# A change to a kernel

A Trainium2 kernel in raw Bass. Each change is traced through the code before it is run; then its result is given, and at the end why.

## The inputs

From the reference program:

~~~python
D_MODEL = 1024
BATCH = 1
SEQ = 512
DEPTH = 1
HEAD_DIM = 64
RWKV_WIDTH = D_MODEL // 2
RWKV_HEADS = RWKV_WIDTH // HEAD_DIM
ATTN_WIDTH = D_MODEL - RWKV_WIDTH
ATTN_HEADS = ATTN_WIDTH // HEAD_DIM
MIX_WIDTH = RWKV_WIDTH + ATTN_WIDTH
DECAY_RANK = 64
ICLR_RANK = 64
GATE_RANK = 128
RWKV_SPLITS = (RWKV_WIDTH, 2 * RWKV_WIDTH, 3 * RWKV_WIDTH, 3 * RWKV_WIDTH + DECAY_RANK, 3 * RWKV_WIDTH + DECAY_RANK + ICLR_RANK)
RWKV_COLS = 3 * RWKV_WIDTH + DECAY_RANK + ICLR_RANK + GATE_RANK
IN_COLS = RWKV_COLS + 3 * ATTN_WIDTH
DILATED_PATTERNS = ((128, 1), (512, 4), (2048, 16))
ROPE_THETA = 10000.0
PEER_HEADS = 8
PEER_N_KEYS = 128
PEER_N_EXPERTS = PEER_N_KEYS * PEER_N_KEYS
PEER_QUERY_DIM = 256
PEER_SUBKEY_DIM = PEER_QUERY_DIM // 2
PEER_TOPK = 16
PEER_TOKEN_BLOCK = 128
RMS_EPS = 1e-6
GN_EPS = 64e-5
kernel_name = 'hybrid_rwkv7_dilated_attn_peer'
_drawn_inputs = setup_inputs
def setup_inputs(seed: int = 0) -> dict:
    key = jax.random.key(seed)
    ks = jax.random.split(key, 22)
    L, D = DEPTH, D_MODEL
    f32 = jnp.float32
    def nrm(k, shape, scale):
        return jax.random.normal(k, shape, f32) * scale
    return {
        'x': nrm(ks[0], (BATCH, SEQ, D), 1.0),
        'norm_mix': 1.0 + nrm(ks[1], (L, D), 0.02),
        'w_in': nrm(ks[2], (L, D, IN_COLS), D ** -0.5),
        'rwkv_mu': jax.random.uniform(ks[3], (L, RWKV_COLS), f32),
        'rwkv_w0': jax.random.uniform(ks[4], (L, RWKV_WIDTH), f32, -6.0, -1.0),
        'rwkv_w_up': nrm(ks[5], (L, DECAY_RANK, RWKV_WIDTH), 0.1),
        'rwkv_a0': nrm(ks[6], (L, RWKV_WIDTH), 0.1),
        'rwkv_a_up': nrm(ks[7], (L, ICLR_RANK, RWKV_WIDTH), 0.5 * ICLR_RANK ** -0.5),
        'rwkv_g_up': nrm(ks[8], (L, GATE_RANK, RWKV_WIDTH), GATE_RANK ** -0.5),
        'rwkv_k_k': 0.85 + nrm(ks[9], (L, RWKV_WIDTH), 0.02),
        'rwkv_k_a': 1.0 + nrm(ks[10], (L, RWKV_WIDTH), 0.02),
        'rwkv_r_k': nrm(ks[11], (L, RWKV_HEADS, HEAD_DIM), 0.1),
        'rwkv_gn_w': 1.0 + nrm(ks[12], (L, RWKV_WIDTH), 0.02),
        'rwkv_gn_b': nrm(ks[13], (L, RWKV_WIDTH), 0.02),
        'w_out': nrm(ks[14], (L, MIX_WIDTH, D), MIX_WIDTH ** -0.5),
        'norm_ffn': 1.0 + nrm(ks[15], (L, D), 0.02),
        'peer_w_q': nrm(ks[16], (L, D, PEER_HEADS * PEER_QUERY_DIM), D ** -0.5),
        'peer_sub_keys': nrm(ks[17], (L, 2, PEER_N_KEYS, PEER_SUBKEY_DIM), PEER_SUBKEY_DIM ** -0.5),
        'peer_u': nrm(ks[18], (L, PEER_N_EXPERTS, D), D ** -0.5),
        'peer_v': nrm(ks[19], (L, PEER_N_EXPERTS, D), 0.5),
        'norm_final': 1.0 + nrm(ks[20], (D,), 0.02),
    }
def setup_inputs(seed=0):
    import zlib
    import numpy as np
    out = dict(_drawn_inputs(seed))
    spreads = {}
    factors = {}
    for name, (base, spread) in spreads.items():
        noise = np.random.default_rng([zlib.crc32(name.encode()), seed]).standard_normal(out[name].shape)
        drawn = base * np.exp(spread * noise) if base else spread * noise
        out[name] = jnp.asarray(drawn.astype(out[name].dtype))
    for name, factor in factors.items():
        out[name] = (out[name] * factor).astype(out[name].dtype)
    return out
~~~

## The kernel

This version passes the check below. Parts that the changes do not touch are left out, as marked.

~~~python
from contextlib import ExitStack
import concourse.bass as bass
import concourse.mybir as mybir
import numpy as np
F32 = mybir.dt.float32
F32R = mybir.dt.float32r
U32 = mybir.dt.uint32
ALU = mybir.AluOpType
ACT = mybir.ActivationFunctionType
AX = mybir.AxisListType.X
P = 128
D = 1024
# ... lines 13 to 15 left out
HD = 64
HP = 4
NHD = 2 * HP
C = 64
NCH = T // C
NRW = 14
NQK = 8
NV = 4
NWIN = NRW + NQK + NV
# ... lines 25 to 58 left out
def build_constants():
# ... lines 60 to 76 left out
        m = 1 << level
        put(f"level{level}", (s // (2 * m) == t // (2 * m)) & (s // m % 2 == 0) & (t // m % 2 == 1))
    put("eye", s == t)
    put("level0_t", (s // 2 == t // 2) & (s < t))
    put("block_ones", (r[:, None] // HD == r[None, :] // HD))
    put("ones", np.ones((P, P)))
    for j in range(HP):
        head = 2 * j + r // HD
        put(f"to_head{j}", head[:, None] == r[None, :] % (2 * HP))
        put(f"from_head{j}", r[:, None] == head[None, :])
    inv_freq = np.float32(10000.0) ** (-np.arange(0, HD, 2, dtype=np.float32) / np.float32(HD))
    ang = np.arange(T, dtype=np.float32)[None, :] * inv_freq[r % (HD // 2)][:, None]
    put("cos", np.cos(ang))
    put("sin", np.sin(ang) * np.where(r % HD < HD // 2, -1.0, 1.0)[:, None])
    cols = []
    for delta in range(TT - 1, -1, -1):
        dist = delta * P + r[:, None] - r[None, :]
        n = ((dist >= 0) & (dist <= 128)).astype(int)
        n += (dist >= 0) & (dist % 4 == 0)
        n += (dist >= 0) & (dist % 16 == 0)
        cols.append(np.where(n > 0, np.log(np.maximum(n, 1)), -1e30))
    put("attn_bias", np.concatenate(cols, axis=1))
    put("keep", np.tile((np.arange(T) % C != 0), (P, 1)))
    return np.concatenate(parts, axis=1)
build_constants()
NCONST = max(b for _, b in CONST_COLS.values())
NKEEP = CONST_COLS["row_starts"][1]
NSCAN = CONST_COLS["level0_t"][1]
PARAM_COLS = {}
_at = 0
for _name, _n in (("g_mix", KT), ("mu", NRW), ("w0", HP), ("a0", HP), ("k_k", HP), ("k_a", HP), ("r_k", HP),
                  ("gn_w", HP), ("gn_b", HP), ("g_ffn", KT)):
    PARAM_COLS[_name] = (_at, _at + _n)
    _at += _n
NPARAM = _at
class Steps:
    def __init__(self, eng, own, counts):
        self.eng, self.own, self.counts, self.last = eng, own, counts, None
    def do(self, ins, signal=None):
        sem = self.own if signal is None else signal
        ins.then_inc(sem, 1)
        self.counts[sem.name] = self.counts.get(sem.name, 0) + 1
        self.last = (sem, self.counts[sem.name])
    def settle(self):
        self.eng.wait_ge(*self.last)
class Shared:
    pass
def next_stage(nc, S):
    for s in S.cleared:
        nc.release_semaphore(s)
    for s in S.stage:
        nc.gpsimd.sem_clear(s)
    S.cleared, S.stage = S.stage, []
def bc(ap, axis, n):
    ap = ap.unsqueeze(axis)
    shape = list(ap.shape)
    shape[axis] = n
    return ap.to_broadcast(shape)
def three_pass(nc, out, w_hi, w_lo, m_hi, m_lo, first, last):
    nc.tensor.matmul(out, w_hi, m_hi, start=first, stop=False)
    nc.tensor.matmul(out, w_hi, m_lo, start=False, stop=False)
    return nc.tensor.matmul(out, w_lo, m_hi, start=False, stop=last)
def stay_warm(nc, S, bank, n):
    for _ in range(n):
        nc.tensor.matmul(S.ps[:, bank, 0:P], S.const("ident"), S.const("ident"), start=True, stop=True)
def project_and_attend(nc, S, dram):
    sem = S.sem
    with ExitStack() as ctx:
        def sb(name, shape, dt=F32):
            return ctx.enter_context(nc.sbuf_tensor(name, shape, dt))
        NS = HP * TT
        xt = sb("x_t", [P, KT, T])
        sq = S.qk
        rstd = sb("x_rstd", [P, T])
        rstd_col = sb("x_rstd_col", [P, TT])
        xn_hi = sb("xn_hi", [P, KT, T], F32R)
        xn_lo = sb("xn_lo", [P, KT, T], F32R)
        raw = sb("win_raw", [P, RAW, D])
        w_hi = sb("win_hi", [P, SPL, D], F32R)
        w_lo = sb("win_lo", [P, SPL, D], F32R)
# ... lines 157 to 163 stand in the diff
        bias = over_x[:, R3 * 2 * T:R3 * 2 * T + T]
        small = over_x[:, (R3 * 2 + 1) * T:]
        mx, nmx, den, rden, nrm, to_head = (small[:, i * 2 * NS:(i + 1) * 2 * NS] for i in range(6))
        to_head = to_head.rearrange("p (j h) -> p j h", j=HP)
        ksq = over_x[:, 0:HP * T].rearrange("p (j t) -> p j t", j=HP)
        sums = over_x[0:NHD, HP * T:HP * T + T]
        a = CONST_COLS["cos"][0] - NSCAN
        probs = (S.gate[:, 1:3, :].rearrange("p a t -> p (a t)"), S.consts[:, a:a + 2 * T])
        pt = [x.rearrange("p (e j q) -> p e j q", e=2, j=TT) for x in probs]
        K, V, WA = S.zm[:, 4:8, :], S.zm[:, 8:12, :], S.zm[:, 12, :]
        NZ1 = 9
        NV0 = NZ1
        NQ0 = NV0 + NV
        NF0 = NQ0 + NQK
        EARLY_Z = list(range(4, 13))
        LATE_Z = [13, 0, 1, 2, 3]
        ORDER = (EARLY_Z + [NRW + NQK + i for i in range(NV)] +
                 [NRW + (i // 2 if i % 2 == 0 else HP + i // 2) for i in range(NQK)] + LATE_Z)
        NFILL = len(LATE_Z)
        UNITS = (8, 4, 2, 3, 2, 2, 3, 2, 2, 3, 2, 2, 3, 2)
        FILLED = [sum(UNITS[:i + 1]) // KT for i in range(len(UNITS))]
        AHEAD = 6
        SUM_AT = 4
        s_param, s_const, s_rest = sem("p_param"), sem("p_const"), sem("p_rest")
        s_rot, s_sin = [sem(f"p_rot{i}") for i in range(2)], sem("p_sin")
        s_sum = sem("p_sum")
        s_x = [sem(f"p_x{k}") for k in range(KT)]
        s_first = [sem(f"p_first{e}") for e in range(2)]
        s_raw = [sem(f"p_raw{i}") for i in range(RAW)]
        s_sq, s_ms, s_mean, s_rstd = sem("p_sq"), sem("p_ms"), sem("p_mean"), sem("p_rstd")
        s_xhi, s_xlo, s_col, s_colc = sem("p_xhi"), sem("p_xlo"), sem("p_col"), sem("p_colc")
        s_hi, s_lo, s_mm, s_out, s_zero = (sem("p_hi"), sem("p_lo"), sem("p_mm"), sem("p_out"),
                                           sem("p_zero"))
        s_z, s_vtok, s_roped = sem("p_z"), sem("p_vtok"), sem("p_roped")
        s_warm, s_hi_half, s_lo_half = sem("p_warm"), sem("p_hi_half"), sem("p_lo_half")
        s_sc, s_bias, s_neg, s_exp, s_prob = sem("a_sc"), sem("a_bias"), sem("a_neg"), sem("a_exp"), sem("a_prob")
        s_tr, s_pt, s_val, s_mix, s_wide = sem("a_tr"), sem("a_pt"), sem("a_val"), sem("a_mix"), sem("a_wide")
        s_vtr, s_vt, s_sums, s_rows, s_sumt = (sem("a_vtr"), sem("a_vt"), sem("a_sum"), sem("a_rows"),
                                               sem("a_sumt"))
        s_ksq, s_ssum, s_nrm, s_inv, s_invt, s_kki = (sem("a_ksq"), sem("a_ssum"), sem("a_nrm"), sem("a_inv"),
                                                      sem("a_invt"), sem("a_kki"))
        NWARM = 15
        halves = [slice(e * D // 2, (e + 1) * D // 2) for e in range(2)]
        block = ctx.enter_context(nc.Block())
        def z_bank(n):
            if n >= NF0:
                return 4 + (n - NF0) % 2
            return (0, 1, 2, 4, 5, 6)[n] if n < AHEAD else n % 3
        def taken(n):
            return n + 1 if n < NZ1 else n - NV + 1
        def bank_free(n):
            if n < AHEAD:
                return 0
            if n < NZ1:
                return n - 5
            if n < NQ0 + 3:
                return NZ1
            if n < NF0:
                return taken(n - 3)
            return taken(n - 2) if n >= NF0 + 2 else 0
        def qk_row(x):
            return x // 2 if x % 2 == 0 else HP + x // 2
        def halves_of_heads():
            return [(a * HD + e * HD // 2, a * HD + (1 - e) * HD // 2) for a in range(2) for e in range(2)]
        def turned_v(j, part):
            cp, hd = divmod(part, 2)
            turned = S.ps[:, 3, :].rearrange("p (q c) -> p q c", c=P)
            return (S.v_chunk[hd * C:(hd + 1) * C, :, j, :].rearrange("p (q e) i -> p q e i", e=2)[:, :, cp, :],
                    turned[cp * C:(cp + 1) * C, :, hd * HD:(hd + 1) * HD])
        def at(i):
            p, t = divmod(i, TT)
            return p, TT - 1 - t
        def width(i):
            return (at(i)[1] + 1) * P
        def both(x, i):
            return x[:, 2 * i:2 * i + 2]
        @block.sync
        def _(sp):
            def swap(x):
                sp.wait_ge(s_out, taken(NQ0 + x))
# ... lines 244 to 250 stand in the diff
                    sp.wait_ge(s_lo, n - RAW + 1)
                if n:
                    sp.dma_start(raw[:, n % RAW, :], dram["win_t"][ORDER[n]]).then_inc(s_raw[n % RAW], 16)
                else:
                    for k in range(KT):
                        sp.dma_start(xt[:, k, :], dram["x_t"][k]).then_inc(s_x[k], 16)
                if NQ0 + 4 <= n < NF0 + 4:
                    swap(n - NQ0 - 4)
                if n == 1:
                    sp.dma_start(S.consts_late[:, :], dram["consts"][:, 0:NKEEP]).then_inc(s_const, 16)
                    sp.dma_start(S.consts[:, :], dram["consts"][:, NSCAN:]).then_inc(s_const, 16)
                    sp.dma_start(S.consts_scan[:, :], dram["consts"][:, NKEEP:NSCAN]).then_inc(s_const, 16)
                if n == 3:
                    sp.dma_start(S.up[:, :, :], dram["up"]).then_inc(s_rest, 16)
                    sp.dma_start(S.g_final[:, :], dram["g_final"]).then_inc(s_rest, 16)
        @block.gpsimd
        def _(pool):
            st = Steps(pool, S.own_pool, S.counts)
            st.do(pool.memset(zb[:, :, 0:1], 0.0), s_zero)
            for k in range(1, KT):
                pool.wait_ge(s_sq, k + 1)
                if k > 1:
                    pool.wait_ge(s_sum, k - 1)
                st.do(pool.tensor_tensor(sq[:, 0, :], sq[:, 0, :], sq[:, k, :], ALU.add), s_sum)
            pool.wait_ge(s_const, 48)
            pool.wait_ge(s_xlo, KT)
            for j in range(HP):
                pool.wait_ge(s_z, j + 1)
                st.do(pool.tensor_scalar(to_head[:, j, :], S.const(f"to_head{j}")[:, 0:NHD], S.param("k_k", j),
                                         S.param("k_k", j), ALU.mult, ALU.mult), s_ksq)
                st.do(pool.tensor_tensor(ksq[:, j, :], K[:, j, :], K[:, j, :], ALU.mult), s_ksq)
        @block.scalar
        def _(act):
            st = Steps(act, S.own_act, S.counts)
            act.dma_start(S.params[:, :], dram["params"]).then_inc(s_param, 16)
            for e in range(2):
                act.dma_start(raw[:, 0, halves[e]], dram["win_t"][ORDER[0]][:, halves[e]]).then_inc(s_first[e], 16)
            def high_x(k):
                act.wait_ge(s_x[k], 16)
                st.do(act.activation(xn_hi[:, k, :], xt[:, k, :], ACT.Copy, scale=S.param("g_mix", k)), s_xhi)
            def high_first(e):
                act.wait_ge(s_first[e], 16)
                st.do(act.activation(w_hi[:, 0, halves[e]], raw[:, 0, halves[e]], ACT.Copy), (s_hi_half, s_hi)[e])
            def high(n):
                act.wait_ge(s_raw[n % RAW], 16 * ((n - (n % RAW == 0)) // RAW + 1))
                if n >= SPL:
                    act.wait_ge(s_mm, n - SPL + 1)
                st.do(act.activation(w_hi[:, n % SPL, :], raw[:, n % RAW, :], ACT.Copy), s_hi)
            def exps(i):
                act.wait_ge(s_neg, i + 1)
                for e in range(2):
                    n = 2 * i + e
                    st.do(act.activation(sm[:, i % R3, e, 0:width(i)], sm[:, i % R3, e, 0:width(i)], ACT.Exp,
                                         bias=nmx[:, n:n + 1], accum_out=den[:, n:n + 1]), s_exp)
            def take(i):
                t = at(i)[1]
                act.wait_ge(s_tr, i + 1)
                if i >= 2:
                    act.wait_ge(s_val, i - 1)
                st.do(act.activation(pt[i % 2][:, :, 0:t + 1, :],
                                     S.ps[:, 2:4, 0:width(i)].rearrange("p e (j q) -> p e j q", q=P), ACT.Copy),
                      s_pt)
            def pair(p):
                act.wait_ge(s_val, TT * (p + 1))
                st.do(act.activation(S.mixed[:, HP + p, :], S.ps[:, 6 + p % 2, :], ACT.Copy), s_mix)
            act.wait_ge(s_param, 16)
            for k in range(KT):
                high_x(k)
                if k in (0, 2):
                    high_first(k // 2)
            for n in range(1, NF0 + 3):
                high(n)
                if n == 1:
                    for k in range(KT):
                        st.do(act.activation(sq[:, k, :], xt[:, k, :], ACT.Square), s_sq)
                if n == SUM_AT + 1:
                    act.wait_ge(s_mean, 2)
                    st.do(act.activation(rstd[:, :], rstd[:, :], ACT.Sqrt), s_rstd)
                if n == NQ0 + 1:
                    act.wait_ge(s_z, NZ1)
                    st.do(act.activation(WA[0:HD, :], WA[0:HD, :], ACT.Tanh))
                if n == NQ0 + 2:
                    act.wait_ge(s_mm, NQ0)
                    act.wait_ge(s_colc, 1)
                    for t in range(TT):
                        st.do(act.activation(S.v_tok[:, t, :], S.ps[:, 4 + t, :], ACT.Copy,
                                             scale=rstd_col[:, t:t + 1]), s_vtok)
                if NQ0 + 2 <= n < NQ0 + 2 + HP:
                    j = n - NQ0 - 2
                    act.wait_ge(s_vtr, j + 1)
                    for part in range(4):
                        st.do(act.activation(*turned_v(j, part), ACT.Copy), s_vt)
            act.wait_ge(s_rest, 32)
            act.wait_ge(s_sums, 1)
            st.do(act.activation(nrm[:, :], nrm[:, :], ACT.Sqrt), s_nrm)
            for i in range(NS + 3):
                if i < NS:
                    exps(i)
                if i >= 2 and i - 2 < NS:
                    take(i - 2)
                if i >= TT + 3 and (i - 3) % TT == 0:
                    pair((i - 3) // TT - 1)
                for f in range(3, NFILL):
                    if i == FILLED.index(f - 2) + 1:
                        high(NF0 + f)
            pair(HP - 1)
        @block.vector
        def _(dve):
            st = Steps(dve, S.own_dve, S.counts)
            v = nc.vector
            def inverse_rms():
                dve.wait_ge(s_ms, 1)
                st.do(v.tensor_scalar(rstd[:, :], S.ps[:, 3, :], 1.0 / D, RMS_EPS, ALU.mult, ALU.add), s_mean)
                st.settle()
                st.do(v.reciprocal(rstd[:, :], rstd[:, :]), s_mean)
                dve.wait_ge(s_rstd, 1)
            def take(n):
                dve.wait_ge(s_mm, n + 1)
                if NQ0 <= n < NF0:
                    st.do(v.tensor_tensor(S.qk[:, qk_row(n - NQ0), :], S.ps[:, z_bank(n), :], rstd[:, :], ALU.mult),
                          s_out)
                    return
                z, z_prev = zb[:, n % 2, 1:T + 1], zb[:, n % 2, 0:T]
                row = ORDER[n]
                if n == 0:
                    dve.wait_ge(s_zero, 1)
                else:
                    st.settle()
                st.do(v.tensor_tensor(z, S.ps[:, z_bank(n), :], rstd[:, :], ALU.mult), s_out)
                st.settle()
                st.do(v.tensor_tensor(zd[:, n % 2, :], z_prev, z, ALU.subtract))
                st.settle()
                st.do(v.scalar_tensor_tensor(S.zm[:, row, :], zd[:, n % 2, :], S.param("mu", row), z, ALU.mult,
                                             ALU.add), s_z)
# ... lines 385 to 391 stand in the diff
            def low_x(k):
                dve.wait_ge(s_xhi, k + 1)
                st.do(v.scalar_tensor_tensor(xn_lo[:, k, :], xt[:, k, :], S.param("g_mix", k),
                                             xn_hi[:, k, :].bitcast(F32), ALU.mult, ALU.subtract), s_xlo)
            def low_first(e):
                dve.wait_ge((s_hi_half, s_hi)[e], 1)
                st.do(v.tensor_tensor(w_lo[:, 0, halves[e]], raw[:, 0, halves[e]],
                                      w_hi[:, 0, halves[e]].bitcast(F32), ALU.subtract), (s_lo_half, s_lo)[e])
            def low(n):
                dve.wait_ge(s_hi, n + 1)
                st.do(v.tensor_tensor(w_lo[:, n % SPL, :], raw[:, n % RAW, :], w_hi[:, n % SPL, :].bitcast(F32),
                                      ALU.subtract), s_lo)
            def taken_after(n):
                if n in (5, 6, 7, 8):
                    return ((1, 2), (3,), (4, 5), (6, 7))[n - 5]
                return (n - 1,) if n == NZ1 or NQ0 < n <= NF0 else ()
            st.do(v.memset(zd[:, 0, 0:P], 0.0), s_warm)
            for k in range(KT):
# ... lines 410 to 416 stand in the diff
                    st.do(v.tensor_scalar(bias, S.const("attn_bias"), HD ** 0.5, None, ALU.mult), s_wide)
                if n == NF0 - 2:
                    dve.wait_ge(s_ssum, 1)
                    st.do(v.tensor_copy(sums, S.ps[0:NHD, 3, :]), s_rows)
                if n == NF0:
                    dve.wait_ge(s_sumt, 1)
                    st.do(v.tensor_copy(nrm[:, :], S.ps[:, 3, 0:TT * NHD]), s_sums)
                if n == SUM_AT:
                    inverse_rms()
                    take(0)
                for m in taken_after(n):
                    take(m)
                if n == SUM_AT + 4:
# ... lines 430 to 436 stand in the diff
                w = i - 1
                if i < NS:
                    n, t = width(i), at(i)[1]
                    if i >= R3:
                        dve.wait_ge(s_tr, i - R3 + 1)
                    for e in range(2):
                        dve.wait_ge(s_sc, 2 * i + e + 1)
                        st.do(v.tensor_tensor_reduce(sm[:, i % R3, e, 0:n], S.ps[:, e, 0:n],
                                                     bias[:, (TT - 1 - t) * P:], HD ** -0.5, LOWEST, ALU.add, ALU.max,
# ... lines 446 to 451 stand in the diff
                    st.settle()
                    for e in range(2):
                        x = sm[:, w % R3, e, 0:width(w)]
                        st.do(v.tensor_scalar(x, x, rden[:, 2 * w + e:2 * w + e + 1], None, ALU.mult), s_prob)
                if i == 2:
                    dve.wait_ge(s_nrm, 1)
                    st.do(v.tensor_scalar(nrm[:, :], nrm[:, :], 1e-12, None, ALU.max))
                    st.settle()
                    st.do(v.reciprocal(nrm[:, :], nrm[:, :]), s_inv)
# ... lines 461 to 466 stand in the diff
                    if f >= 3 and i == FILLED.index(f - 2) + 2:
                        low(NF0 + f)
        @block.tensor
        def _(pe):
            def tile_k(n, k):
                w = slice(k * P, (k + 1) * P)
                return three_pass(nc, S.ps[:, z_bank(n), :], w_hi[:, n % SPL, w], w_lo[:, n % SPL, w],
                                  xn_hi[:, k, :], xn_lo[:, k, :], k == 0, k == KT - 1)
            def square_sum():
                pe.wait_ge(s_const, 48)
                pe.wait_ge(s_sum, KT - 1)
                nc.tensor.matmul(S.ps[:, 3, :], S.const("ones"), sq[:, 0, :], start=True, stop=True).then_inc(s_ms, 1)
            def inverse_rms_by_token():
                pe.wait_ge(s_rstd, 1)
                for t in range(TT):
                    last = nc.tensor.transpose(S.ps[:, 3, t * P:(t + 1) * P], rstd[:, t * P:(t + 1) * P],
                                               S.const("ident"))
                last.then_inc(s_col, 1)
            def turn_v(j):
                pe.wait_ge(*((s_vt, 4 * j) if j else (s_colc, 1)))
                pe.wait_ge(s_z, HP + j + 1)
                for q in range(TT):
                    last = nc.tensor.transpose(S.ps[:, 3, q * P:(q + 1) * P], V[:, j, q * P:(q + 1) * P],
                                               S.const("ident"))
                last.then_inc(s_vtr, 1)
            def key_square_sums():
                pe.wait_ge(s_ksq, 2 * HP)
                pe.wait_ge(s_vt, 4 * HP)
                for j in range(HP):
                    last = nc.tensor.matmul(S.ps[0:NHD, 3, :], to_head[:, j, :], ksq[:, j, :], start=j == 0,
                                            stop=j == HP - 1)
                last.then_inc(s_ssum, 1)
            def turn_sums():
                pe.wait_ge(s_rows, 1)
                for q in range(TT):
                    last = nc.tensor.transpose(S.ps[:, 3, q * NHD:(q + 1) * NHD], sums[:, q * P:(q + 1) * P],
                                               S.const("ident")[0:NHD, 0:NHD])
                last.then_inc(s_sumt, 1)
            def turn_norms():
                pe.wait_ge(s_inv, 1)
                pe.wait_ge(s_vtok, TT)
                for q in range(TT):
                    last = nc.tensor.transpose(S.ps[0:NHD, 7, q * P:(q + 1) * P], nrm[:, q * NHD:(q + 1) * NHD],
                                               S.const("ident"))
                last.then_inc(s_invt, 1)
            def scores(i):
                p, t = at(i)
                if t == TT - 1:
# ... lines 515 to 521 stand in the diff
                pe.wait_ge(s_prob, 2 * (i + 1))
                pe.wait_ge(*((s_pt, i) if i else (s_sums, 1)))
                for e in range(2):
                    for j in range(at(i)[1] + 1):
                        last = nc.tensor.transpose(S.ps[:, 2 + e, j * P:(j + 1) * P],
                                                   sm[:, i % R3, e, j * P:(j + 1) * P], S.const("ident"))
                last.then_inc(s_tr, 1)
            def values(i):
                p, t = at(i)
                pe.wait_ge(s_pt, i + 1)
                if t == TT - 1:
                    if p == 0:
                        pe.wait_ge(s_vtok, TT)
                    elif p == 1:
                        pe.wait_ge(s_kki, 1)
                    else:
                        pe.wait_ge(s_mix, p - 1)
                for j in range(t + 1):
                    for e in range(2):
                        h = 2 * p + e
                        last = nc.tensor.matmul(S.ps[HD * e:HD * e + HD, 6 + p % 2, t * P:(t + 1) * P],
                                                S.v_tok[:, j, h * HD:(h + 1) * HD], pt[i % 2][:, e, j, :],
                                                start=j == 0, stop=j == t)
                last.then_inc(s_val, 1)
            pe.wait_ge(s_warm, 1)
            for i in range(NWARM):
                nc.tensor.matmul(S.ps[:, 7, 0:P], zd[:, 0, 0:P], zd[:, 0, 0:P], start=True, stop=True)
            for n in range(NF0):
                if n == SUM_AT + 3:
                    inverse_rms_by_token()
                if NQ0 <= n < NQ0 + HP:
                    turn_v(n - NQ0)
                if n == NQ0 + HP:
                    key_square_sums()
                if n == NF0 - 2:
                    turn_sums()
                pe.wait_ge(*((s_lo, n + 1) if n else (s_lo_half, 1)))
                if NV0 <= n < NQ0:
                    kk = n - NV0
                    if kk == 0:
                        pe.wait_ge(s_out, AHEAD)
                    for t in range(TT):
                        x = slice(t * P, (t + 1) * P)
                        for j in range(2):
                            k, w = 2 * kk + j, slice(j * T, (j + 1) * T)
                            last = three_pass(nc, S.ps[:, 4 + t, :], xn_hi[:, k, x], xn_lo[:, k, x],
                                              w_hi[:, n % SPL, w], w_lo[:, n % SPL, w], k == 0, k == KT - 1)
                else:
                    if bank_free(n):
                        pe.wait_ge(s_out, bank_free(n))
                    for k in range(KT):
                        if n == 0 and k == KT // 2:
                            pe.wait_ge(s_lo, 1)
                        if n == 3 and k == 2:
                            square_sum()
                        if n == 0:
                            pe.wait_ge(s_xlo, k + 1)
                        last = tile_k(n, k)
                last.then_inc(s_mm, 1)
            unit = 0
            for i in range(NS + 3):
                def fill(count):
                    nonlocal unit
                    for _ in range(count):
                        f, k = divmod(unit, KT)
                        n = NF0 + f
                        if k == 0:
                            pe.wait_ge(s_lo, n + 1)
                            if f < 2:
                                pe.wait_ge(s_vtok, TT)
                            else:
                                pe.wait_ge(s_out, bank_free(n))
                        last = tile_k(n, k)
                        if k == KT - 1:
                            last.then_inc(s_mm, 1)
                        unit += 1
                share = UNITS[i] if i < len(UNITS) else 0
                if i < NS:
                    scores(i)
                fill(share - share // 2)
# ... lines 602 to 612 left out
    after = S.after[:, :, x].rearrange("p j (n t) -> p j n t", t=C)
# ... lines 614 to 632 left out
def prepare(nc, S, dram):
    sem = S.sem
    with ExitStack() as ctx:
# ... lines 636 to 647 left out
        def _(pe):
            for j in range(HP):
                w = slice(j * P, (j + 1) * P)
                nc.tensor.matmul(S.ps[:, j, :], S.up[0:HD, 0, w], WA[0:HD, :], start=True, stop=True).then_inc(s_up, 1)
                nc.tensor.matmul(S.ps[:, HP + j, :], S.up[HD:P, 1, w], WA[HD:P, :], start=True,
                                 stop=True).then_inc(s_up, 1)
            for j in range(HP):
                pe.wait_ge(s_act, 2 * j + 1)
                nc.tensor.matmul(S.ps[:, j, :], S.const(f"from_head{j}")[0:NHD, :], S.kk_inv[:, :], start=True,
# ... lines 657 to 680 left out
        def _(pool):
# ... lines 682 to 684 left out
            for j in range(HP):
                st.do(pool.tensor_scalar(S.rk_ones[:, j, :], S.const("block_ones"), S.param("r_k", j), None, ALU.mult))
        @block.vector
        def _(dve):
            st = Steps(dve, S.own_dve, S.counts)
            v = nc.vector
            def running_sum(j):
                dve.wait_ge(s_act, 2 * j + 1)
                st.do(v.tensor_tensor_scan(cum[:, j, :], S.const("keep"), sw[:, j, :], 0.0, ALU.mult, ALU.add), s_cum)
# ... lines 694 to 716 left out
def norm_step(S, dve, v, st, step, half):
# ... lines 718 to 721 left out
    if step == 0:
        st.do(v.tensor_reduce(mean, y, AX, ALU.add))
        st.settle()
        st.do(v.tensor_scalar(mean, mean, 1.0 / HD, None, ALU.mult))
    elif step == 1:
        st.do(v.tensor_tensor(y, y, bc(mean, 2, HD), ALU.subtract))
    elif step == 2:
        st.do(v.tensor_tensor(sq, y, y, ALU.mult))
    elif step == 3:
        st.do(v.tensor_reduce(var, sq, AX, ALU.add))
        st.settle()
        st.do(v.tensor_scalar(var, var, 1.0 / HD, GN_EPS, ALU.mult, ALU.add))
        st.settle()
        st.do(v.reciprocal(var, var), S.y_var_ready)
    else:
        dve.wait_ge(S.y_std_ready, half + 1)
        st.do(v.tensor_tensor(y, y, bc(var, 2, HD), ALU.mult), S.y_normed)
def scan(nc, S, dram):
    sem = S.sem
    with ExitStack() as ctx:
        def sb(name, shape, dt=F32):
            return ctx.enter_context(nc.sbuf_tensor(name, shape, dt))
        HC = NCH // 2
        HW = C // 2
# ... lines 746 to 752 left out
        early = sb("v_products", [P, HC, 3, HP, HD])
        late = S.decays[:, :, :, :].rearrange("p w j t -> p (w j t)")[:, 0:HC * 3 * HP * HD].rearrange(
# ... lines 755 to 762 left out
        S.y_sq = S.k_new[:, 0:2, :].rearrange("p a (g i) -> p (a g) i", i=HD)
# ... lines 764 to 782 left out
        eye = S.const("eye")
# ... lines 784 to 802 left out
        def _(pool):
# ... lines 804 to 806 left out
            def level_mask(half, level, c):
# ... lines 808 to 811 left out
                st.do(pool.tensor_tensor(l_level(half, level)[:, c], lt[:, c],
                                         bc(bc(S.const(f"level{level + 1}"), 1, HP), 1, c.stop - c.start), ALU.mult),
# ... lines 814 to 1000 left out
        def _(dve):
            st = Steps(dve, S.own_dve, S.counts)
            v = nc.vector
            def masked(dst, bank, w, mask, signal):
                src = S.ps[:, bank, :].rearrange("p (j w t) -> p j w t", j=HP, w=2)[:, :, w, :]
                st.do(v.tensor_tensor(dst, src, bc(S.const(mask), 1, HP), ALU.mult), signal)
# ... lines 1007 to 1020 left out
            def inverses(half):
# ... lines 1022 to 1028 left out
                for level in range(NL):
                    n = HC * (half * NL + level)
                    m = 2 << level
                    for c in range(HC):
                        dve.wait_ge(s_y, n + c + 1)
                        if level == NL - 1:
                            to = tt[:, half * HC + c, :, HW:C]
                            st.do(v.tensor_tensor(to, to, cut(level_bank(half, c), FULL, C)[:, :, HW:C], ALU.add), s_yadd)
                        else:
                            to = tc[:, c].rearrange("p j (b w m) -> p j b w m", w=2, m=m)[:, :, :, 0, :]
                            term = cut(level_bank(half, c), FULL, C)[:, :, 0:HW]
                            st.do(v.tensor_tensor(to, to, term.rearrange("p j (b m) -> p j b m", m=m), ALU.add), s_yadd)
# ... lines 1041 to 1054 left out
            def chain(ch, beside):
# ... lines 1056 to 1062 left out
                st.do(v.tensor_tensor(pre, pre, bc(S.pc[:, :, ch], 2, HD), ALU.mult))
# ... lines 1064 to 1091 left out
def finish(nc, S, dram):
# ... lines 1093 to 1095 left out
    with ExitStack() as ctx:
        def sb(name, shape, dt=F32):
            return ctx.enter_context(nc.sbuf_tensor(name, shape, dt))
        M = S.mixed
# ... lines 1100 to 1116 left out
        def turned(q, a, pp, h):
            src = S.ps[:, 6 + a, :].rearrange("p (c h t) -> p c h t", c=4, h=2)
            return (M[h * HD:(h + 1) * HD, 2 * a + pp, q * 256:(q + 1) * 256].rearrange("p (c t) -> p c t", t=C),
                    src[pp * HD:(pp + 1) * HD, :, h, :])
# ... lines 1121 to 1133 left out
        def _(act):
# ... lines 1135 to 1140 left out
            def take_first(a):
                act.wait_ge(s_tr, a + 1)
                for pp in range(2):
                    for h in range(2):
                        to, src = turned(0, a, pp, h)
                        st.do(act.activation(to, src, ACT.Copy), S.y_taken)
# ... lines 1147 to 1158 left out
            for pp in range(2):
                for h in range(2):
                    to, src = turned(1, 0, pp, h)
                    st.do(act.activation(to, src, ACT.Copy), s_back)
# ... lines 1163 to 1204 left out
        def _(dve):
# ... lines 1206 to 1224 left out
            S.y_sq = S.zm[:, 8:10, :].rearrange("p a (g i) -> p (a g) i", i=HD)
# ... lines 1226 to 1281 left out
            def low(t):
                for half in range(2):
                    low_half(t, half)
# ... lines 1285 to 1290 left out
            low(0)
            add(2)
            low(1)
# ... lines 1294 to 1299 left out
            low(GT)
        @block.tensor
        def _(pe):
            def first_turn(q):
                pe.wait_ge(S.y_normed, q + 1)
                for a in range(2):
                    if q:
                        pe.wait_ge(S.y_taken, 4 * (a + 1))
                    for c in range(4):
                        last = nc.tensor.transpose(
                            S.ps[:, 6 + a, c * P:(c + 1) * P],
                            S.y_chunk[:, 4 * q + c, 2 * a:2 * a + 2, :].rearrange("p j i -> p (j i)"),
                            S.const("ident"))
# ... lines 1313 to 1326 left out
            def transposes(t):
                pe.wait_ge(s_sc, t + 1)
                for k in range(KT):
                    last = nc.tensor.transpose(tile_bank(t, k // 4)[:, k % 4, :], xs[:, t, k * P:(k + 1) * P],
                                               S.const("ident"))
# ... lines 1332 to 1373 left out
def route(nc, S, dram):
# ... lines 1375 to 1382 left out
    with ExitStack() as ctx:
# ... lines 1384 to 1408 left out
        tab = S.mixed[:, 0:3, :].rearrange("p w (t k) -> p w t k", k=PH * TOPK)
# ... lines 1410 to 1414 left out
        s_sub, s_e, s_eq, s_mul, s_keys, s_tr, s_out = (
# ... lines 1416 to 1446 left out
        def _(act):
# ... lines 1448 to 1472 left out
            for i in range(NW + 2):
# ... lines 1474 to 1485 left out
                if i == NW - 1:
                    for e, w in enumerate((2, 1)):
                        act.wait_ge(s_tr, e + 1)
                        st.do(act.activation(S.tab[:, w, 0:TD], S.ps[:, 5 + w, 0:TD], ACT.Copy), s_out)
                if i == NW:
                    act.wait_ge(s_tr, 3)
                    st.do(act.activation(S.tab[:, 0, 0:TD], S.ps[:, 5, 0:TD], ACT.Copy), s_out)
# ... lines 1493 to 1500 left out
        def _(pe):
# ... lines 1502 to 1513 left out
            def turn_table(w):
                pe.wait_ge(s_keys, (2 * NM + 1, 2 * NM, 2 * NM - 1)[w])
                for t in range(GT):
                    last = nc.tensor.transpose(S.ps[:, 5 + w, t * P:(t + 1) * P], tab[:, w, t, :], S.const("ident"))
# ... lines 1518 to 1541 left out
        def _(dve):
# ... lines 1543 to 1545 left out
            def mark(m):
# ... lines 1547 to 1552 left out
                starts, p_ = bc(S.const("row_starts"), 1, TH * TOPK), bc(posf[:, 0, :], 2, TOPK)
# ... lines 1554 to 1568 left out
                st.do(v.tensor_tensor(wide[1][:, :, :], bc(S.const("iota")[:, 0:TOPK], 1, TH * TOPK),
# ... lines 1570 to 1640 left out
def experts(nc, S, dram):
# ... lines 1642 to 1653 left out
    with ExitStack() as ctx:
# ... lines 1655 to 1658 left out
        ahead = S.mixed[:, 0:HR, 0:TD]
# ... lines 1660 to 1662 left out
        minus_row = S.mixed[:, 4, :]
# ... lines 1664 to 1689 left out
        s_ss, s_norm, s_root, s_sc, s_out = sem("e_ss"), sem("e_norm"), sem("e_root"), sem("e_sc"), sem("e_out")
# ... lines 1691 to 1720 left out
        def _(sp):
# ... lines 1722 to 1766 left out
            for i, t in enumerate((GT, *range(GT))):
                for d in range(2):
                    w = slice(d * T, (d + 1) * T)
                    sp.wait_ge(s_sc, 2 * i + d + 1)
                    sp.dma_start(dram["out"][t * P:(t + 1) * P, w], S.h[:, t, w]).then_inc(s_out, 16)
            sp.wait_ge(s_out, 32 * TT)
# ... lines 1773 to 1796 left out
        def _(act):
# ... lines 1798 to 1802 left out
            def mark_rows(r):
                if r >= R:
                    act.wait_ge(s_used, r - R + 1)
                for q in range(Q):
                    act.activation(rows[r % R][:, q, :], S.const("iota"), ACT.Abs,
# ... lines 1808 to 1893 left out
        def _(dve):
# ... lines 1895 to 1901 left out
            def one_hot(r):
                if r >= R:
                    dve.wait_ge(s_used, r - R + 1)
                for q in range(Q):
                    tok = r * Q + q
                    v.tensor_scalar(cols[r % R][:, q, :], S.const("iota"), tab[:, 1, tok:tok + 1],
                                    tab[:, 2, tok:tok + 1], ALU.is_equal, ALU.mult).then_inc(s_cols, 1)
                if not by_act(r):
                    v.tensor_tensor(rows[r % R][:, :, :], bc(S.const("iota"), 1, Q),
# ... lines 1911 to 2054 left out
def build(nc, dram):
    with ExitStack() as ctx:
        def sb(name, shape, dt=F32):
            return ctx.enter_context(nc.sbuf_tensor(name, shape, dt))
        S = Shared()
        S.counts = {}
        S.stage, S.cleared = [], []
# ... lines 2062 to 2064 left out
        S.sem = lambda name: ctx.enter_context(nc.semaphore(name))
        S.wq_in = [S.sem(f"q_raw{i}") for i in range(RQ)]
        S.y_var_ready, S.y_std_ready, S.y_normed, S.y_taken = (S.sem("n_var"), S.sem("n_std"), S.sem("n_y"),
                                                               S.sem("n_taken"))
        S.wout_in = [S.sem(f"m_raw{i}") for i in range(HP)]
        S.route_stored = [S.sem(f"q_ahead{i}") for i in range(3)]
        S.own_dve, S.own_act, S.own_pool = S.sem("own_dve"), S.sem("own_act"), S.sem("own_pool")
        S.sem = stage_sem
        S.ps = ctx.enter_context(nc.psum_tensor("ps", [P, 8, 512], F32))
        S.consts_late = sb("consts_late", [P, NKEEP])
        S.params = sb("params", [P, NPARAM])
        S.g_final = sb("g_final", [P, D])
        def const(name):
            a, b = CONST_COLS[name]
            if b <= NKEEP:
                return S.consts_late[:, a:b]
            return S.consts_scan[:, a - NKEEP:b - NKEEP] if b <= NSCAN else S.consts[:, a - NSCAN:b - NSCAN]
        S.const = const
        S.param = lambda name, j: S.params[:, PARAM_COLS[name][0] + j:PARAM_COLS[name][0] + j + 1]
        S.param_all = lambda name: S.params[:, PARAM_COLS[name][0]:PARAM_COLS[name][1]]
        with ExitStack() as front:
            def sf(name, shape, dt=F32):
                return front.enter_context(nc.sbuf_tensor(name, shape, dt))
            S.mixed = sf("mixed", [P, KT, T])
            S.tab = S.mixed[:, 5:8, :]
# ... lines 2090 to 2094 left out
            S.v_chunk = S.mixed[:, 0:HP, :].rearrange("p a t -> p (a t)").rearrange("p (n j i) -> p n j i", n=NCH, j=HP)
# ... lines 2096 to 2100 left out
            with ExitStack() as rwkv:
# ... lines 2102 to 2104 left out
                    S.consts = until_scan.enter_context(nc.sbuf_tensor("consts", [P, NCONST - NSCAN], F32))
# ... lines 2106 to 2109 left out
                with ExitStack() as attn:
                    S.qk = attn.enter_context(nc.sbuf_tensor("qk", [P, NQK, T], F32))
# ... lines 2112 to 2114 left out
                with ExitStack() as chunks:
# ... lines 2116 to 2128 left out
                    S.y_chunk = S.zm[:, 4:8, :].rearrange("p a (b j i) -> p (a b) j i", b=2, i=HD)
# ... lines 2130 to 2146 left out
def kernel(**inputs):
# ... lines 2148 to 2153 left out
    cols = (NRW + NQK) * P
    win_cols = w_in[:, :cols].reshape(KT, P, NRW + NQK, P).transpose(2, 1, 0, 3).reshape(NRW + NQK, P, D)
# ... lines 2156 to 2162 left out
    none = np.zeros((HD, T), np.float32)
# ... lines 2164 to 2192 left out
~~~

## The check

Each version is built for the chip and then run in the instruction-level simulator with its race detector on. The run must end, and the outputs must be finite and agree with the reference within bounds. A version can fail by a data race, a semaphore race, a deadlock, NaN or inf, wrong values, a read of memory that it has not written, or a refusal by the build. The simulator fills memory that was never written with NaN and refuses most reads of bytes that still belong to an earlier tile.

## Change 1, to the kernel above

~~~diff
--- before.py
+++ after.py
@@ -157,7 +157,7 @@
         zb = sb("z_shift", [P, 2, T + 1])
         zd = sb("z_delta", [P, 2, T])
         tmp = sb("rope_tmp", [P, 2, T])
-        rot = zd
+        rot = [zd[:, x % 2, :] for x in range(NQK - 2)] + [S.mixed[:, x, :] for x in range(NQK - 2, NQK)]
         R3 = 3
         over_x = xt[:, :, :].rearrange("p k t -> p (k t)")
         sm = over_x[:, 0:R3 * 2 * T].rearrange("p (r e t) -> p r e t", r=R3, e=2)
@@ -244,7 +244,7 @@
                 if x >= 2:
                     sp.wait_ge(s_sin, x - 1)
                 for to, frm in halves_of_heads():
-                    sp.dma_start(rot[to:to + HD // 2, x % 2, :],
+                    sp.dma_start(rot[x][to:to + HD // 2, :],
                                  S.qk[frm:frm + HD // 2, qk_row(x), :]).then_inc(s_rot[x % 2], 16)
             for n in range(NWIN):
                 if n >= RAW:
@@ -385,7 +385,7 @@
             def rope(x):
                 m = qk_row(x)
                 dve.wait_ge(s_rot[x % 2], 64 * (x // 2 + 1))
-                st.do(v.tensor_tensor(tmp[:, x % 2, :], rot[:, x % 2, :], S.const("sin"), ALU.mult), s_sin)
+                st.do(v.tensor_tensor(tmp[:, x % 2, :], rot[x], S.const("sin"), ALU.mult), s_sin)
                 st.do(v.tensor_tensor(S.qk[:, m, :], S.qk[:, m, :], S.const("cos"), ALU.mult))
                 st.settle()
                 st.do(v.tensor_tensor(S.qk[:, m, :], S.qk[:, m, :], tmp[:, x % 2, :], ALU.add), s_roped)
@@ -410,7 +410,7 @@
                 low_x(k)
                 if k in (0, 2):
                     low_first(k // 2)
-            for n in range(1, NF0 + 3):
+            for n in range(1, NF0 + 2):
                 low(n)
                 if n == NV0 + 1:
                     dve.wait_ge(s_sq, KT)
@@ -430,7 +430,7 @@
                     dve.wait_ge(s_col, 1)
                     st.do(v.tensor_copy(rstd_col[:, :], S.ps[:, 3, :].rearrange("p (t x) -> p t x", x=P)[:, :, 0]),
                           s_colc)
-                if NQ0 + 2 <= n < NQ0 + 2 + NQK:
+                if NQ0 + 2 <= n < NF0:
                     rope(n - 2 - NQ0)
             dve.wait_ge(s_wide, 1)
             for i in range(NS + 1):
@@ -446,6 +446,8 @@
                                                      mx[:, 2 * i + e:2 * i + e + 1]), s_bias)
                     dve.wait_ge(s_bias, 2 * i + 2)
                     st.do(v.tensor_scalar(both(nmx, i), both(mx, i), -1.0, None, ALU.mult), s_neg)
+                if i == 0:
+                    low(NF0 + 2)
                 if w >= 0:
                     dve.wait_ge(s_exp, 2 * w + 2)
                     st.do(v.reciprocal(both(rden, w), both(den, w)))
@@ -461,6 +463,8 @@
                 if i == 4:
                     dve.wait_ge(s_invt, 1)
                     st.do(v.tensor_copy(S.kk_inv[:, :], S.ps[0:NHD, 7, :]), s_kki)
+                if i in (4, 5):
+                    rope(NQK - 6 + i)
                 for f in range(NFILL):
                     if i == FILLED.index(f + 1) + 1:
                         take(NF0 + f)
@@ -515,7 +519,7 @@
                     pe.wait_ge(s_roped, 2 * p + 2)
                 for e in range(2):
                     h = slice(e * HD, (e + 1) * HD)
-                    pe.wait_ge(*((s_bias, 2 * (i - 1) + e + 1) if i else (s_out, taken(NF0 - 1))))
+                    pe.wait_ge(*((s_bias, 2 * (i - 1) + e + 1) if i else (s_out, taken(NF0 - 3 + e))))
                     nc.tensor.matmul(S.ps[:, e, 0:width(i)], S.qk[h, p, t * P:(t + 1) * P],
                                      S.qk[h, HP + p, 0:width(i)], start=True, stop=True).then_inc(s_sc, 1)
             def turn(i):
~~~

### Trace

1. The diff, hunk by hunk.
 - `rot` becomes a list: x=0..5 keep `zd[:, x % 2, :]`, and x=6,7 become `S.mixed[:, 6, :]` and `S.mixed[:, 7, :]`.
 - `swap` and `rope` index that list.
 - The DVE window loop ends at n=NF0+1=22 instead of 23.
 - Rope inside that loop covers n=15..20, so x=0..5.
 - `low(NF0 + 2)`=low(23) moves to attention trip i=0.
 - rope(6) and rope(7) move to attention trips i=4 and i=5 on DVE.
 - `scores(0)` waits for `taken(NF0 - 3 + e)` in place of `taken(NF0 - 1)`.

2. Numbers: T=512, TT=4, KT=8, NZ1=NV0=9, NQ0=13, NF0=21, NS=16. `RAW` and `SPL` are in left-out lines.

3. New home of rot. Does `S.mixed[:, 6:8]` collide with anything live? `S.v_chunk` covers rows 0..3. `pair(p)` writes row HP+p, so row 6 at p=2 and row 7 at p=3. pair(2) waits `s_val` 12, which needs values(11), then turn(11), then `s_prob` 24. DVE issues that product at i=12, long after rope(6) at i=4. pair(3) is later still, and its scores wait for `s_roped` 8. The DMA writes both 32-row halves of each head, so all 128 partitions are written before rope reads them, under `s_rot` 64*(x//2+1)=256. Rows 6 and 7 are sound. The operand is a [128,512] SBUF view, which is legal.

4. The swap counters. swap(6) runs at SP n=23 and waits `s_out` 16 and `s_sin` 5. rope(4) at DVE n=19 gives `s_sin` 5. swap(7) waits `s_sin` 6, given by rope(5) at n=20. `s_rot[0]` receives 64 from each of x=0,2,4,6, and each swap starts only after the previous sharer was awaited, so no early increment fills a count. take(20) runs at n=21, which the loop still reaches, so `s_out` 17 arrives.

5. low(23) moved: is there a cycle? At DVE i=0 it waits `s_hi` 24, which comes from high(23) on ACT, before exps(0). high(23) waits `s_mm` 24-SPL. If `SPL` is 2, that is 22, so tile 21. The PE finishes that tile from the eight units of trip 0, needing `s_lo` 22 and `s_vtok`, both given earlier. Its consumer, tile 23, starts at unit 16 in PE trip 3 and needs `s_lo` 24, given at DVE i=0. DVE i=0 first waits `s_sc` 1 and 2, and scores(0) needs `s_roped` 2. No cycle is visible. The loop trip n=23 held no other action in the printed conditions.

6. scores(0) waits. For e=0 it waits taken(18)=15, and for e=1 taken(19)=16. The bank of window n in this range is n%3, so n=18 has bank 0, n=19 bank 1 and n=20 bank 2. Bank e=0 was last emptied by take(18) and bank 1 by take(19). The narrower wait covers exactly the banks written. Bank 2 is written by turn(0), which waits `s_prob`, after take(20) in DVE order. The operands for p=0 are x=0 and x=1, guarded by `s_roped`. This closes.

7. The ropes at i=4 and 5: what else do they read? `rope` reads `tmp`, a tensor of its own, then `S.qk` row 3 or 7, then `S.const("sin")` and `S.const("cos")`. Who else uses the table bytes? The kernel has `a = CONST_COLS["cos"][0] - NSCAN` and `probs = (S.gate[:, 1:3, :]..., S.consts[:, a:a + 2 * T])`. `put("cos")` and `put("sin")` are adjacent, T columns each, and `const` returns `S.consts[:, a - NSCAN:...]` for columns past NSCAN. So `pt[1]` is exactly the cos table (columns 0..511) followed by the sin table (512..1023).

8. Who writes `pt[1]`? ACT `take(i)` writes `pt[i % 2][:, :, 0:t + 1, :]`. take(1) has t=2, so it writes cos 0..383 (e=0) and sin 0..383 (e=1). take(3) has t=0, so it writes cos 0..127 and sin 0..127. In the earlier code every rope was issued in the window loop, so every `s_prob` came after the last table read, and take(1) needs `s_tr` 2, which needs `s_prob` 4. That order covered the reuse. Now ropes 6 and 7 stand after `s_prob` 4.

9. rope(6) against take(1). take(1) waits only `s_tr` 2; turn(1) needs `s_prob` 4, which DVE issues at i=2. ACT runs it at its trip 3, right after exps(3). At i=4 DVE waits `s_tr` 2, `s_sc` 10, `s_exp` 8 and `s_invt` 1. `s_exp` 8 is exps(3), the instruction just before take(1), so it does not cover take(1). The PE lines that place `turn_norms` are left out, so `s_invt` may or may not imply take(1) done. If it does, rope(6) reads probabilities as its tables; if not, the two are unordered.

10. rope(7) against take(3), free of that gap. take(3) follows exps(5) on ACT, which waits `s_neg` 6, issued by DVE at i=5 before rope(7). Its other waits are `s_tr` 4 (turn(3): `s_prob` 8, issued at DVE i=4) and `s_val` 2. None of these is signalled after rope(7). In the other direction, DVE at i=5 waits `s_tr` 3, `s_sc` 12, `s_exp` 10 and `s_rot[1]`, and none of these implies `s_pt` 4. So ACT writes cos and sin 0..127 while DVE reads them, with no semaphore between. The engines run independently and meet only through semaphores, as the Trainium skill's big-picture page says, and unsynchronised access to one memory is a hazard.

11. Weighing. The relocation to `S.mixed`, the low(23) move and the bank waits hold. The late ropes read cos and sin from bytes that ACT reuses as `pt[1]`. rope(7) against take(3) is unordered on every schedule, and rope(6) against take(1) very likely so. The clobbered tables would also give wrong values for head pair 3, but the race detector should report first. The forecast is a data race on `S.consts`.

Verdict before the run: it fails with a data race (chance of passing: 3 in 100).

### Result

The version failed with a data race.

~~~text
RaceCondition: Single-core race (core 0)
READ(consts) without proper synchronization with prior op WRITE(consts) which is Activation instruction #78, but this READ is only synchronized with Activation instructions through #77.
Prior Instruction I-347 : ACT Activation wait:S[a_tr]>=2 out=[dt.float32@consts_set+1280:[[3328, 128], [512, 2], [1, 384]]] in=[dt.float32@ps_set+1024:[[4096, 128], [512, 2], [1, 384]], 0, 1, 0] func=ActivationFunctionType.Copy  update:S[a_pt]++1
Current Instruction I-697 : DVE TensorTensor wait:S[p_rot0]>=256 out=[dt.float32@rope_tmp_set:[[1024, 128], [1, 512]]] in=[dt.float32@mixed_set+3072:[[4096, 128], [1, 512]], dt.float32@consts_set+1792:[[3328, 128], [1, 512]]] op=AluOpType.mult  update:S[p_sin]++1
~~~

## Trying a fix

Step 9 found it. I-347, with `a_tr`>=2 and 384 columns, is take(1) writing `pt[1]`; I-697, with `p_rot0`>=256, mixed +3072 and consts +1792, is rope(6) reading sin. Step 10's rope(7) against take(3) is the same slip. Both ropes must precede take(1)'s `s_prob` 4.

~~~diff
--- before.py
+++ after.py
@@ -464,6 +464,6 @@
                     dve.wait_ge(s_invt, 1)
                     st.do(v.tensor_copy(S.kk_inv[:, :], S.ps[0:NHD, 7, :]), s_kki)
-                if i in (4, 5):
-                    rope(NQK - 6 + i)
+                if i in (0, 1):
+                    rope(NQK - 2 + i)
                 for f in range(NFILL):
                     if i == FILLED.index(f + 1) + 1:
~~~

rope(6) and rope(7) now precede the i=2 products that raise `s_prob` to 4, so turn(1) and take(1) follow every table read. swap(7) needs `s_sin` 6 and `s_out` 17, both from the window loop. Its SP trip needs `s_lo` 25-RAW, met before rope(7) for any RAW of at least 1, so no cycle shows. The new `rot` rows stay free until pair(2). The left-out lines and a fault hidden behind the first remain the risk. Chance of passing: 90 in 100.

The patched version passed the check.

The run confirms that the order through `s_prob` closes the race on `consts`, with no deadlock or wrong value; it was not run on a chip. The patch cures the fault. It gives up four trips of each rope's deferral: trips 0 and 1 now, not 4 and 5. "Both ropes must precede take(1)'s `s_prob` 4" is too strong: `take(1)` must follow their table reads, and another signal could order that. The move to `S.mixed` was not tested alone.

## Why change 1 failed

`st.do` raises `s_prob` on DVE, and `take(1)` waits on PE's `s_tr`, which waits on `s_prob`. Before the change that chain protected the tables, because every rope stood in the window loop, ahead of every `s_prob`.

The deciding rule is the one that the trace takes from the Trainium skill's big-picture page: engines meet only through semaphores.

A chip is harmed: at `i == 5` DVE awaits `s_exp` 10, which FIFO ACT reaches only after `take(1)`, so `rope(7)` reads probabilities as its tables (not run).

The trace in hindsight. Steps 7 to 9 decided it: they hold that `pt[1]` is the cos and sin tables and that the `s_exp` wait before `rope(6)` stops one instruction short of `take(1)`.

Step 9 left `s_invt` open because the lines placing `turn_norms` are left out; the message settles that it does not cover `take(1)`. Step 5 took `SPL` as 2 to judge the moved `low(23)`; the patched version keeps that move, and no deadlock came of it in the simulator.

Step 10's second fault, `rope(7)` against `take(3)`, is not named by the message. The patched version lacks it: `rope(6)` precedes every `s_prob`, and `rope(7)` precedes `s_prob` 3 and 4, so both stand before anything that lets `take(1)` or `take(3)` start.

To carry over. When a read of a table is moved later, look up every other name laid over those bytes and check that the next writer there waits, directly or through a chain, on the moved read's own signal or on something ordered after that read, not merely that the read's own inputs are ready.
